# A change to a kernel

A Trainium2 kernel in raw Bass. Each change is traced through the code before it is run; then its result is given, and at the end why.

## The inputs

From the reference program:

~~~python
D_MODEL = 1024
BATCH = 1
SEQ = 512
DEPTH = 1
DEC_BATCH = 1
DEC_SEQ = 256
PAST_LEN = 128
D_MIX = D_MODEL
D_ATT = D_MIX // 2
D_CONV = D_MIX - D_ATT
ATT_HEAD_DIM = 64
N_ATT_HEADS = D_ATT // (2 * ATT_HEAD_DIM)
N_MAPS = 2 * N_ATT_HEADS
V_HEAD_DIM = 2 * ATT_HEAD_DIM
CONV_WIDTH = 3
D_IN = 3 * D_ATT + 3 * D_CONV
Q_BLOCK = 128
NUM_BUCKETS = 32
MAX_DISTANCE = 128
N_GROUPS = 4
EXPERTS_PER_GROUP = 4
N_EXPERTS = N_GROUPS * EXPERTS_PER_GROUP
TOP_K_IN_GROUP = 2
D_EXPERT = 256
PLE_DIM = 256
EPS = 1e-6
kernel_name = "hymba_diffattn_shortconv_hmoe_encoder"
_drawn_inputs = setup_inputs
def setup_inputs(seed: int = 0) -> dict:
    key = jax.random.key(seed)
    ks = jax.random.split(key, 26)
    f32 = jnp.float32
    nrm = lambda k, shape, s: jax.random.normal(k, shape, f32) * s
    gain = lambda k, shape: 1.0 + 0.02 * jax.random.normal(k, shape, f32)
    return {
        "x_prompt": nrm(ks[0], (BATCH, SEQ, D_MODEL), 1.0),
        "x_sample": nrm(ks[1], (DEC_BATCH, DEC_SEQ, D_MODEL), 1.0),
        "p_prompt": nrm(ks[2], (DEPTH, BATCH, SEQ, PLE_DIM), 1.0),
        "p_sample": nrm(ks[3], (DEPTH, DEC_BATCH, DEC_SEQ, PLE_DIM), 1.0),
        "norm_mix": gain(ks[4], (DEPTH, D_MODEL)),
        "w_in": nrm(ks[5], (DEPTH, D_MODEL, D_IN), D_MODEL ** -0.5),
        "q_norm": gain(ks[6], (DEPTH, ATT_HEAD_DIM)),
        "k_norm": gain(ks[7], (DEPTH, ATT_HEAD_DIM)),
        "lambda_q1": nrm(ks[8], (DEPTH, ATT_HEAD_DIM), 0.1),
        "lambda_k1": nrm(ks[9], (DEPTH, ATT_HEAD_DIM), 0.1),
        "lambda_q2": nrm(ks[10], (DEPTH, ATT_HEAD_DIM), 0.1),
        "lambda_k2": nrm(ks[11], (DEPTH, ATT_HEAD_DIM), 0.1),
        "attn_sub_norm": gain(ks[12], (DEPTH, V_HEAD_DIM)),
        "conv_w": nrm(ks[13], (DEPTH, CONV_WIDTH, D_CONV), CONV_WIDTH ** -0.5),
        "w_out": nrm(ks[14], (DEPTH, D_MIX, D_MODEL), D_MIX ** -0.5),
        "rel_bias": nrm(ks[15], (NUM_BUCKETS, N_MAPS), 0.1),
        "norm_ffn": gain(ks[16], (DEPTH, D_MODEL)),
        "w_group": nrm(ks[17], (DEPTH, D_MODEL, N_GROUPS), D_MODEL ** -0.5),
        "b_group": nrm(ks[18], (DEPTH, N_GROUPS), 0.01),
        "w_erouter": nrm(ks[19], (DEPTH, D_MODEL, N_EXPERTS), D_MODEL ** -0.5),
        "b_erouter": nrm(ks[20], (DEPTH, N_EXPERTS), 0.01),
        "w_gate_up": nrm(ks[21], (DEPTH, N_EXPERTS, D_MODEL, 2 * D_EXPERT), D_MODEL ** -0.5),
        "w_down": nrm(ks[22], (DEPTH, N_EXPERTS, D_EXPERT, D_MODEL), D_EXPERT ** -0.5),
        "w_ple_proj": nrm(ks[23], (DEPTH, PLE_DIM, D_MODEL), PLE_DIM ** -0.5),
        "w_ple_gate": nrm(ks[24], (DEPTH, D_MODEL, D_MODEL), D_MODEL ** -0.5),
        "ple_norm": gain(ks[25], (DEPTH, D_MODEL)),
    }
def setup_inputs(seed=0):
    import zlib
    import numpy as np
    out = dict(_drawn_inputs(seed))
    spreads = {}
    factors = {'q_norm': 3.594,
     'k_norm': 2.901,
     'lambda_k1': 8.0,
     'lambda_q2': 8.0,
     'attn_sub_norm': 4.706,
     'norm_ffn': 2.847,
     'b_group': 6.245,
     'b_erouter': 5.25,
     'ple_norm': 7.369}
    for name, (base, spread) in spreads.items():
        noise = np.random.default_rng([zlib.crc32(name.encode()), seed]).standard_normal(out[name].shape)
        drawn = base * np.exp(spread * noise) if base else spread * noise
        out[name] = __import__('jax').numpy.asarray(drawn.astype(out[name].dtype))
    for name, factor in factors.items():
        out[name] = (out[name] * factor).astype(out[name].dtype)
    return out
~~~

## The kernel

This version passes the check below. Parts that the changes do not touch are left out, as marked.

~~~python
from contextlib import ExitStack
import numpy as np
import concourse.bass as bass
from concourse import mybir
F32 = mybir.dt.float32
F32R = mybir.dt.float32r
F16 = mybir.dt.float16
I32 = mybir.dt.int32
U32 = mybir.dt.uint32
ALU = mybir.AluOpType
ACT = mybir.ActivationFunctionType
AX_X = mybir.AxisListType.X
P = 128
D = 1024
KD = D // P
SEQS = (512, 256)
TOK = sum(SEQS)
TILES = TOK // P
# ... lines 19 to 26 left out
G = 4
EPG = 4
E = G * EPG
# ... lines 30 to 33 left out
N = 512
ROUTES = G + E
PAIRS = 2 * TOK
# ... lines 37 to 42 left out
MOE_ORDER = list(range(E))
CONV_B, X_B, GATE_B, Q_B, K_B, V_B = range(6)
IN_UNITS, OUT_UNITS, PLE_UNITS, MOE_UNITS, FIN_UNITS = 24, 8, 2, 6, 8
OUT0 = IN_UNITS
PLE0 = OUT0 + OUT_UNITS
MOE0 = PLE0 + PLE_UNITS
# ... lines 49 to 55 left out
L_IOTA, L_TOK = 0, P
L_N = L_TOK + 2 * TILES
SETS = OVER_TILES + 2
C_N = C_SEQ + SETS
def constants():
    late = np.zeros((P, L_N), np.float32)
# ... lines 62 to 71 left out
    c[:, C_SEQ:C_N] = 1 + E * np.arange(1, SETS + 1)
    rel = np.arange(REL) - REL // 2
    n = np.abs(rel)
    starts = [1, 2, 3, 4, 5, 6, 7, 8, 12, 16, 23, 32, 46, 64, 91]
    bucket = sum((n >= s).astype(int) for s in starts) + np.where(rel > 0, BUCKETS // 2, 0)
# ... lines 77 to 83 stand in the diff
    y_dram = nc.dram_tensor("moe_rows", (PAIRS, D), F32, kind="Internal").ap()
    ctx = ExitStack()
    with ctx:
        base = 16512
        sizes = dict(W=WS * 8192, RAW=RS * 4096, A=49152, R1=12288, R2=12288, R3=12288, R4=12288,
# ... lines 89 to 93 left out
        def sb(name, shape, dt, region, off=0):
            return nc.alloc_sbuf_tensor_at(name, shape, dt, offset=at[region] + off)
        small = [0]
        def sm(name, n, dt=F32):
            t = sb(name, [P, n], dt, "S", small[0])
            small[0] += (4 * n + 31) // 32 * 32
            assert small[0] <= sizes["S"], small[0]
            return t
# ... lines 102 to 118 left out
        x2 = [sb(f"x2_{i}", [P, D], F32, "R3", 4096 * i) for i in range(TILES)]
# ... lines 120 to 146 left out
        pTs = [sb(f"p_T{i}", [P, 2, TOK], F32R, "R2", 6144 * i) for i in range(2)]
# ... lines 148 to 163 left out
        sg = sb("moe_silu", [P, DE], F32, "R1", 2048)
        act_t = sb("moe_act", [P, DE], F32, "R1", 3072)
# ... lines 166 to 171 stand in the diff
        outb = sb("out_tile", [P, D], F32, "R1", 8192)
        roff = [0]
        def rt(name, *shape, dt=F32):
            n = int(np.prod(shape))
# ... lines 176 to 190 left out
        r_ge = rt("r_ge", TILES, G)
        r_gs = rt("r_gs", TILES)
        r_e2 = rt("r_e2", TILES)
# ... lines 194 to 196 left out
        gain = sb("gain_row", [P, D], F32, "S", small[0])
# ... lines 198 to 200 left out
            t = sb(name, [P, *shape], dt, "S", small[0] + goff[0])
# ... lines 202 to 204 left out
        cl = gt("late_sb", L_N)
        r_gm, r_m1, r_m2 = gt("r_gm", TILES), gt("r_m1", TILES), gt("r_m2", TILES)
        r_O = gt("r_O", 2, TILES, E)
# ... lines 208 to 229 left out
        x_rstd, x_veps = sm("x_rstd", TILES), sm("x_veps", TILES)
        qk_ss = sm("qk_ss", 96)
        mn, Z, rz = (sm(n, 48) for n in ("mn", "Z", "rz"))
        ratio, o_ssq = sm("ratio", 24), sm("o_ssq", 24)
        x2_ssq = sm("x2_ssq", TILES)
# ... lines 235 to 240 stand in the diff
        bank = [ctx.enter_context(nc.psum_tensor(f"bank{i}", [P, N], F32)) for i in range(8)]
        def sem(name):
            return ctx.enter_context(nc.semaphore(name))
        c_ld = sem("consts_loaded")
        gain_ld = sem("gain_loaded")
        raw_ld = [sem(f"raw_loaded{i}") for i in range(RS)]
        more_ld = [sem(f"raw_more_loaded{i}") for i in range(6)]
        room_ld = [sem(f"raw_room_loaded{i}") for i in range(6)]
        x2_st = sem("x2_stored")
        hi_done, lo_done = sem("w_hi_done"), sem("w_lo_done")
        w_used = sem("w_unit_used")
        part_ld = [sem(f"part_loaded{j}") for j in range(4)]
# ... lines 253 to 255 left out
        pe_t = sem("pe_transposed")
        t_free = [sem(f"t_bank_free{i}") for i in range(4)]
# ... lines 258 to 264 stand in the diff
        pe_b, a_b, b_st = sem("pe_bias"), sem("act_bias"), sem("bias_stored")
        toep_ld = [sem(f"toep_loaded{i}") for i in range(HEADS)]
# ... lines 267 to 277 left out
        d_lg, a_g, a_e2, d_m, pe_rk, d_route = (sem(n) for n in (
            "dve_logits", "act_group_exp", "act_second_exp", "dve_masks", "pe_ranks", "dve_routed"))
        p_ld, a_p, d_p, pe_ple, a_ple = (sem(n) for n in (
# ... lines 281 to 287 stand in the diff
        pe_gu, a_si, d_act, pe_aT2, a_aT2, d_aT2, pe_y, a_y = (sem(n) for n in (
            "pe_gate_up", "act_silu", "dve_act", "pe_actT", "act_actT_hi", "dve_actT_lo",
            "pe_down", "act_y"))
        y_st = [sem(f"y_stored{i}") for i in range(2)]
        lp_ld = [sem(f"loop_w_loaded{i}") for i in range(6)]
        lp_hi, lp_lo, lp_used, lp_free, lp_done = (sem(n) for n in (
# ... lines 294 to 300 left out
        pk_ld = [sem(f"picked{i}") for i in range(2)]
        d_x3, pe_x3, a_x3, d_x3t, pe_g, a_g2, d_out = (sem(n) for n in (
            "dve_x3", "pe_x3T", "act_x3_hi", "dve_x3_lo", "pe_gate", "act_sigmoid", "dve_out",
# ... lines 304 to 309 stand in the diff
        def tk(i):
            return slice(i * P, (i + 1) * P)
# ... lines 312 to 325 left out
        def out_unit_used(eng, j):
            if j % 4 < 3:
                eng.wait_ge(w_used, 19 + (0, 1, 4, 5, 2, 6).index(j))
# ... lines 329 to 334 stand in the diff
        CONSUMED += [(LAST, 4), (LAST, 5)]
        STREAM = [u for u in CONSUMED if u[0] > 1] + [(LAST + 1, g) for g in range(FIN_UNITS)]
        AT = {u: k for k, u in enumerate(STREAM)}
# ... lines 338 to 362 left out
        def moe_hi(unit, sets=None):
            src, loaded, n = moe_raw(unit)
            if sets is None:
                nc.scalar.wait_ge(loaded, 16 * n)
            else:
                nc.scalar.wait_ge(lp_ld[unit[1]], sets * 16 + 16)
            w_free(nc.scalar, unit)
            nc.scalar.activation(W[:, WSLOT[unit], 0], src, ACT.Copy).then_inc(hi_done, 1)
        def moe_lo(unit):
            nc.vector.wait_ge(hi_done, MOE0 + AT[unit] + 1)
            slot = WSLOT[unit]
            nc.vector.tensor_tensor(W[:, slot, 1], moe_raw(unit)[0], f(W[:, slot, 0]),
                                    ALU.subtract).then_inc(lo_done, 1)
        def raw(u):
            return RAW[:, u % RS], raw_ld[u % RS], u // RS + 1
        def split_hi(u):
            src, loaded, n = raw(u)
            nc.scalar.wait_ge(loaded, 16 * n)
            nc.scalar.activation(W[:, u % WS, 0], src, ACT.Copy).then_inc(hi_done, 1)
        def split_lo(u):
            nc.vector.wait_ge(hi_done, u + 1)
            nc.vector.tensor_tensor(W[:, u % WS, 1], raw(u)[0], f(W[:, u % WS, 0]),
                                    ALU.subtract).then_inc(lo_done, 1)
# ... lines 386 to 416 left out
        def _(sp):
            def unit(src, u):
                dst, loaded, _ = raw(u)
                if u >= RS:
                    sp.wait_ge(lo_done, u - RS + 1)
                sp.dma_start(dst, src).then_inc(loaded, 16)
            def x_row(i):
# ... lines 424 to 427 left out
                sp.dma_start(xrow[i % 3][:], x[tk(i)]).then_inc(xrow_ld[i % 3], 16)
# ... lines 429 to 432 left out
            sp.dma_start(xTr[0][:, 0], xT[0, :, 0]).then_inc(part_ld[0], 16)
            unit(w_in[0], 0)
            sp.dma_start(xTr[0][:, 1], xT[0, :, 1]).then_inc(xrow_ld[2], 16)
            for j in range(1, 4):
                sp.dma_start(xTr[j][:], xT[j]).then_inc(part_ld[j], 16)
# ... lines 438 to 440 left out
            for u in range(4, PLE0):
# ... lines 442 to 445 left out
                if u == 8:
                    sp.wait_ge(a_b, 2)
# ... lines 448 to 453 stand in the diff
            sp.wait_ge(pe_acc, TILES * V_B + VP)
# ... lines 455 to 457 left out
            sp.dma_start(gain2[:], gains[1]).then_inc(gain2_ld, 16)
            def x_again(i):
                if i == 0:
                    sp.wait_ge(lo_done, PLE0 - 1)
                else:
                    sp.wait_ge(d_x2, 2 * i)
                sp.dma_start(xr[:], x[tk(i)]).then_inc(xr_ld, 16)
            def store_h2(i):
                if i < TILES - 1:
                    sp.wait_ge(d_h2, 2 * i + 2)
                    sp.dma_start(h2_dram[tk(i)], h2[i % 2][:]).then_inc(h_st[i % 2], 16)
                    return
                for half in range(2):
                    c = slice(half * N, (half + 1) * N)
                    sp.wait_ge(a_x2, TILES + 2 + half)
                    sp.dma_start(h2_dram[tk(i), c], h2_last[:, c]).then_inc(h_st[i % 2], 16)
# ... lines 474 to 476 left out
            def first_unit(j):
                sp.dma_start(first_raw[j][:], w_moe[E - 1, j]).then_inc(raw(MOE0 + j)[1], 16)
            def store_x2(i):
                sp.dma_start(x2_dram[tk(i)], x2[i][:]).then_inc(x2_st, 16)
            def moe_unit(unit):
                t, j = unit
                dst, loaded, _ = moe_raw(unit)
                if t > LAST:
                    src = w_gate[j]
                else:
                    src = w_moe[MOE_ORDER[t - 1], j]
                if t > 4:
                    last_use = (t - 3, j) if j < 6 else (t - 1, j - 6)
                    sp.wait_ge(lo_done, MOE0 + AT[last_use] + 1)
                sp.dma_start(dst, src).then_inc(loaded, 16)
# ... lines 492 to 505 left out
            for j in range(4, 6):
                sp.wait_ge(lo_done, MOE0 + j - RS + 1)
                sp.dma_start(RAW[:, (MOE0 + j) % RS], w_moe[E - 1, j]).then_inc(lp_ld[j], 16)
# ... lines 509 to 523 left out
            def set_unit(src, j):
                sp.dma_start(RAW[:, (MOE0 + j) % RS], src[j]).then_inc(lp_ld[j], 16)
# ... lines 526 to 547 left out
            for j in range(4, 6):
                moe_unit((3, j))
            for j in range(2, 4):
                moe_unit((5, j))
            for j in range(4, 6):
# ... lines 553 to 585 stand in the diff
                    sp.wait_ge(d_out, 2 * i + half + 1)
                    sp.dma_start(dst[:, c], outb[:, c]).then_inc(o_st[half], 16)
# ... lines 588 to 590 left out
        def _(pool):
# ... lines 592 to 594 left out
            def inv_root(ss, n, e):
                steps[0] += 1
                pool.tensor_scalar(ss, ss, e, None, ALU.add).then_inc(g_sum, 1)
# ... lines 598 to 600 left out
            pool.tensor_scalar(x_veps[:], x_rstd[:], EPS, EPS, ALU.add, ALU.mult).then_inc(g_xr, 1)
# ... lines 602 to 623 left out
            pool.tensor_scalar(x2_part[:], x2_part[:], EPS, None, ALU.add).then_inc(g_sum, 1)
# ... lines 625 to 627 left out
            pool.tensor_tensor(last, last, x2_part[:], ALU.add).then_inc(g_sum, 1)
            pool.wait_ge(g_sum, steps[0])
            pool.tensor_tensor(last, last, mhalf[:, 0:1], ALU.pow).then_inc(g_x2, 1)
            def fetch(buf, rows_, loaded):
                pool.indirect_dma_start(buf[:], None, h2_dram,
                                        bass.IndirectOffsetOnAxis(ap=rows_, axis=0),
                                        bounds_check=TOK - 1, oob_is_err=False).then_inc(loaded, 16)
# ... lines 635 to 662 left out
            fetch(xg[0], now_u[:], lp_xg)
            for i in range(2):
# ... lines 665 to 670 stand in the diff
                put(yb[0], now_d[:], lp_st)
                pool.wait_ge(lp_st, i * 16 + 16)
# ... lines 673 to 680 left out
            pool.sem_inc(lp_done, 1)
            for t in range(1, LAST + 1):
# ... lines 683 to 688 stand in the diff
            pool.wait_ge(a_ple, 3 * TILES)
            inv_root(e_ssq[:], TILES, EPS).then_inc(g_es, 1)
        @block.scalar
        def _(act):
            act.dma_start(colv[:, 0:15 + 2 * KD], cols).then_inc(gain_ld, 16)
            def x_hi(k):
                if k == 1:
                    act.wait_ge(xrow_ld[2], 16)
                elif k % 2 == 0:
                    act.wait_ge(part_ld[k // 2], 16)
# ... lines 699 to 711 left out
            act.wait_ge(gain_ld, 16)
            x_hi(0)
            act.wait_ge(raw_ld[0], 16)
            act.activation(W[:, 0, 0, 0], RAW[:, 0, 0], ACT.Copy).then_inc(a_xh, 1)
            x_hi_sample(0)
            x_hi(1)
            act.activation(W[:, 0, 0, 1], RAW[:, 0, 1], ACT.Copy).then_inc(hi_done, 1)
# ... lines 719 to 724 left out
            act.dma_start(cst[:], consts).then_inc(c_ld, 16)
            act.dma_start(halves16[:], counts).then_inc(c_ld, 16)
# ... lines 727 to 729 left out
            act.dma_start(hot_sb[:], hot).then_inc(c_ld, 16)
# ... lines 731 to 757 left out
            for b in range(6):
                for i in range(TILES if b < V_B else VP):
# ... lines 760 to 764 left out
                    elif b == X_B:
                        m = TJ[b] + i
                        act.wait_ge(pe_t, m + 1)
                        act.activation(uT[:, :, tk(i)], bank[3 + m % 4][:].rearrange(
                            "p (k t) -> p k t", k=4), ACT.Copy).then_inc(t_free[m % 4], 1)
# ... lines 770 to 887 left out
            act.activation(pTs[0][:], p_raw[:], ACT.Copy).then_inc(a_p, 1)
# ... lines 889 to 901 left out
            def ple_out(i):
                for half in range(2):
                    act.wait_ge(pe_ple, 2 * i + half + 1)
                    act.activation(ple[i][:, half * N:(half + 1) * N], bank[PLE_BANK[i][half]][:],
                                   ACT.Copy).then_inc(a_ple, 1)
# ... lines 907 to 912 left out
            act.activation(r_ge[:], r_ge[:], ACT.Exp).then_inc(a_g, 1)
            act.wait_ge(d_lg, 2)
            act.activation(r_e2[:], r_e2[:], ACT.Exp).then_inc(a_e2, 1)
# ... lines 916 to 932 left out
            def actT_hi(t):
                act.wait_ge(pe_aT2, t)
                out_actT_hi().then_inc(a_aT2, 1)
            def y_out(t):
                if t > 2:
                    act.wait_ge(y_st[t % 2], 16 * ((t - 1) // 2))
                elif t == 2:
                    act.wait_ge(lp_done, 1)
                for half in range(2):
                    act.wait_ge(pe_y, 2 * t - 1 + half)
                    act.activation(yb[t % 2][:, half], bank[4 + half][:], ACT.Copy).then_inc(a_y, 1)
            def loop_hi(i, j):
                act.wait_ge(lp_ld[j], i * 16 + 16)
                act.activation(W[:, WSLOT[1, j], 0], RAW[:, (MOE0 + j) % RS], ACT.Copy).then_inc(lp_hi, 1)
# ... lines 947 to 955 left out
            with act.Fori(0, n) as i:
# ... lines 957 to 962 left out
                act.activation(act32[:], bank[3][:, 0:DE].rearrange("p (k t) -> p k t", k=2),
                               ACT.Copy).then_inc(lp_aat, 1)
                loop_hi(i, 3)
                act.wait_ge(lp_free, i + 1)
                for half in range(2):
                    act.wait_ge(lp_y, i * 2 + (half + 1))
                    act.activation(yb[0][:, half], bank[4 + half][:], ACT.Copy).then_inc(lp_ay, 1)
# ... lines 970 to 972 left out
            for j in range(3):
                moe_hi((2, j))
# ... lines 975 to 985 stand in the diff
                        moe_hi((t + 1, 2), n if t == 3 else None)
                    actT_hi(t - 1)
                if t < LAST:
                    moe_hi((t + 1, 3), n if t == 3 else None)
                moe_hi((t, 4))
                silu(t)
                if t < LAST:
                    xT_hi(t + 1)
                moe_hi((t, 5))
                if t + 2 <= LAST:
# ... lines 996 to 1011 stand in the diff
            def ple_square(i):
                if i:
# ... lines 1014 to 1025 stand in the diff
                for half in range(2):
                    act.wait_ge(pe_g, 2 * i + half + 1)
                    if i >= 1:
                        act.wait_ge(d_out, 2 * (i - 1) + half + 1)
                    act.activation(sig[:, half * N:(half + 1) * N], bank[2 * (i % 2) + half][:],
                                   ACT.Sigmoid).then_inc(a_g2, 1)
        @block.vector
        def _(dve):
            steps = [0]
            def link(ins):
                steps[0] += 1
                ins.then_inc(dch, 1)
                dve.wait_ge(dch, steps[0])
# ... lines 1039 to 1049 left out
            dve.wait_ge(gain_ld, 16)
# ... lines 1051 to 1057 left out
            dve.tensor_tensor(W[:, 0, 1, 1], RAW[:, 0, 1], f(W[:, 0, 0, 1]),
                              ALU.subtract).then_inc(lo_done, 1)
# ... lines 1060 to 1079 left out
            def gate_mul(i):
# ... lines 1081 to 1084 left out
                dve.tensor_tensor(gc[i][:], tbank(m), convT[:, :, tk(i)], ALU.mult).then_inc(t_free[m % 4], 1)
# ... lines 1086 to 1110 left out
            def combine(w):
# ... lines 1112 to 1118 left out
                dve.scalar_tensor_tensor(out=s0, in0=s1, scalar=ratio[:, w:w + 1], in1=s0,
                                         op0=ALU.mult, op1=ALU.add).then_inc(d_a, 1)
# ... lines 1121 to 1124 left out
            for b in range(6):
                for i in range(TILES if b < V_B else VP):
# ... lines 1127 to 1134 left out
                    elif b in (Q_B, K_B):
# ... lines 1136 to 1142 left out
                        dve.reduce_sum(ss, sq_tmp[:].rearrange("p (m d) -> p m d", m=MAPS),
                                       AX_X).then_inc(d_ss, 1)
# ... lines 1145 to 1198 left out
            def x2_sum(i, half):
# ... lines 1200 to 1202 left out
                dve.tensor_tensor(x2[i][:, c], bank[1 + half][:], xr[:, c], ALU.add).then_inc(d_x2, 1)
# ... lines 1204 to 1214 left out
            def logits(i, b=7):
                dve.wait_ge(pe_r, i + 1)
                dve.wait_ge(g_x2, i + 1)
                ins = dve.scalar_tensor_tensor(out=r_lg[:, i], in0=bank[b][:, 0:ROUTES],
                                               scalar=x2_ssq[:, i:i + 1], in1=bias_row[:],
                                               op0=ALU.mult, op1=ALU.add)
# ... lines 1221 to 1226 stand in the diff
                                            bc(bank[b][:, 32:32 + E].unsqueeze(1), [2, E]), ALU.mult)
                ins.then_inc(d_r, 1)
            def tile_hots(i):
                dve.wait_ge(d_r, i + 2)
                link(dve.reduce_sum(t_rk[:], t_t[:], AX_X))
# ... lines 1232 to 1243 left out
                dve.tensor_tensor(t_rank_hot[:], bc(cl[:, L_IOTA:L_IOTA + P].unsqueeze(1), [2, P]),
                                  bc(t_md[:].unsqueeze(2), [2, P]), ALU.is_equal).then_inc(d_hot, 1)
# ... lines 1246 to 1251 left out
            def top(i, part):
# ... lines 1253 to 1268 left out
                else:
                    best(r_O[:, 1, i], r_lem[:], r_m2[:, i:i + 1])
                    dve.tensor_tensor(r_M[:, i], r_O[:, 0, i], r_O[:, 1, i], ALU.add).then_inc(d_m, 1)
# ... lines 1272 to 1277 left out
            for w in range(1, NI + 1):
# ... lines 1279 to 1293 left out
                    split_conv_lo(0)
                if w in SPLIT_AT:
# ... lines 1296 to 1302 stand in the diff
                if w < NI:
                    combine(w)
# ... lines 1305 to 1316 left out
            dve.tensor_tensor(pTs[1][:], p_raw[:], f(pTs[0][:]), ALU.subtract).then_inc(d_p, 1)
# ... lines 1318 to 1343 left out
            dve.tensor_tensor(p_hots[:], bc(cl[:, L_IOTA:L_IOTA + P].unsqueeze(1), [6, P]),
                              bc(p_rk[:].unsqueeze(2), [6, P]), ALU.is_equal).then_inc(d_hot, 1)
            dve.tensor_tensor(r_ge[:], r_lg[:, :, 0:G], bc(r_gm[:].unsqueeze(2), [TILES, G]),
                              ALU.subtract).then_inc(d_lg, 1)
            dve.tensor_tensor(r_e2[:], r_m2[:], r_m1[:], ALU.subtract).then_inc(d_lg, 1)
# ... lines 1349 to 1354 left out
            dve.tensor_tensor(src_u[:, main], val_f[:, main], sec_f[:, main], ALU.add).then_inc(d_tab, 1)
# ... lines 1356 to 1383 left out
            dve.tensor_scalar(trips[:], r_inc[:, E - 1:E], 1.0, None, ALU.add).then_inc(d_route, 1)
# ... lines 1385 to 1393 left out
            dve.tensor_tensor(q_hots[:], bc(cl[:, L_IOTA:L_IOTA + P].unsqueeze(1), [6, P]),
                              bc(p_md[:].unsqueeze(2), [6, P]), ALU.is_equal).then_inc(d_hot, 1)
# ... lines 1396 to 1411 left out
            def actT_lo(t):
                dve.wait_ge(a_aT2, t)
                out_actT_lo().then_inc(d_aT2, 1)
# ... lines 1415 to 1427 left out
            dve.tensor_tensor(src_u[:, over], val_f[:, over], sec_f[:, over], ALU.add).then_inc(d_tab, 1)
# ... lines 1429 to 1443 left out
            moe_lo((2, 0))
            moe_lo((2, 1))
            xT_lo(2)
            moe_lo((2, 2))
            moe_lo((2, 3))
# ... lines 1449 to 1455 stand in the diff
                    actT_lo(t - 1)
                if t < LAST:
                    moe_lo((t + 1, 3))
                moe_lo((t, 4))
                act_mul(t)
                if t < LAST:
                    xT_lo(t + 1)
                moe_lo((t, 5))
# ... lines 1464 to 1517 stand in the diff
                    c = slice(half * N, (half + 1) * N)
                    dve.wait_ge(a_g2, 2 * i + half + 1)
                    if i >= 1:
                        dve.wait_ge(o_st[half], 16 * i)
                    link(dve.scalar_tensor_tensor(out=outb[:, c], in0=sig[:, c],
                                                  scalar=e_ssq[:, i:i + 1], in1=ple[i][:, c],
# ... lines 1524 to 1529 stand in the diff
                for q in range(k):
                    ins = pe.transpose(out[:, q * P:(q + 1) * P], src[:, (first + q) * P:(first + q + 1) * P],
                                       ident)
                ins.then_inc(inc, 1)
# ... lines 1534 to 1573 left out
            def out_part(i, half, ks, hi, lo):
                for k in ks:
                    u = OUT0 + 4 * half + k // 2
                    if i == 0 and k % 2 == 0:
                        pe.wait_ge(lo_done, u + 1)
# ... lines 1579 to 1593 left out
            for u, i, ks in ([(0, i, (k,)) for k in range(2) for i in range(TILES)]
                             + [(u, i, (2 * u, 2 * u + 1)) for u in range(1, 4) for i in range(TILES)]):
                    for k in ks:
                        if i == 0:
                            pe.wait_ge(d_xl, 2 * k + 2)
                            if k > 0:
                                pe.wait_ge(lo_done, u + 1)
# ... lines 1601 to 1603 left out
                        h_, q = parts(i)
# ... lines 1605 to 1614 left out
            def project(b, i, ks):
# ... lines 1616 to 1618 left out
                h_, q = parts(i)
                for k in ks:
                    u = 4 * b + k // 2
                    if i == 0 and k % 2 == 0:
                        pe.wait_ge(lo_done, u + 1)
# ... lines 1624 to 1779 left out
            pe.wait_ge(d_hot, TILES - 1)
# ... lines 1781 to 1804 left out
            def unit_split(t, j):
                if t == 1:
                    pe.wait_ge(lp_lo, n * 4 + (j + 1))
                else:
                    pe.wait_ge(lo_done, MOE0 + AT[t, j] + 1)
# ... lines 1810 to 1816 left out
            def down(t):
# ... lines 1818 to 1825 left out
                pe.wait_ge(a_y, 2 * (t - 1))
# ... lines 1827 to 1829 left out
            def keep_clock(n, out, a, b):
                for _ in range(n):
                    pe.matmul(out, a, b, start=True, stop=True)
# ... lines 1833 to 1849 left out
            for t in range(1, LAST + 1):
# ... lines 1851 to 1858 left out
                if 1 < t < LAST:
# ... lines 1860 to 1873 stand in the diff
                if i >= 2:
# ... lines 1875 to 1880 stand in the diff
                        pe.wait_ge(lo_done, MOE0 + AT[LAST + 1, g] + 1)
                    w = W[:, WSLOT[LAST + 1, g]]
# ... lines 1883 to 1893 stand in the diff
    k, n = w.shape
    return np.ascontiguousarray(
        w.reshape(k // 256, 2, P, n // N, N).transpose(3, 0, 2, 1, 4).reshape(-1, P, 2, N))
def kernel(**inputs):
# ... lines 1898 to 1908 left out
    cst, hot, late = constants()
    data = {
# ... lines 1911 to 1926 left out
        "rows": np.broadcast_to(np.concatenate([
# ... lines 1928 to 1930 left out
        "consts": cst,
# ... lines 1932 to 1937 stand in the diff
    for name, arr in data.items():
        arr = np.ascontiguousarray(arr)
# ... lines 1940 to 1948 left out
~~~

## The check

Each version is built for the chip and then run in the instruction-level simulator with its race detector on. The run must end, and the outputs must be finite and agree with the reference within bounds. A version can fail by a data race, a semaphore race, a deadlock, NaN or inf, wrong values, a read of memory that it has not written, or a refusal by the build. The simulator fills memory that was never written with NaN and refuses most reads of bytes that still belong to an earlier tile.

## Change 1, to the kernel above

~~~diff
--- before.py
+++ after.py
@@ -77,7 +77,7 @@
     hot = (np.arange(BUCKETS)[:, None] == bucket[None, :]).astype(np.float32)
     return c, hot, late
 def build(nc, x, xT, pT, w_in, w_out, w_ple, w_moe, w_gate, w_route, gains, cols, rows, rel_bias,
-          consts, counts, hot, late, y_prompt, y_sample):
+          consts, counts, hot, late, zeros, y_prompt, y_sample):
     bias_dram = nc.dram_tensor("bias_table", (MAPS, REL), F32, kind="Internal").ap()
     h2_dram = nc.dram_tensor("h2_rows", (TOK, D), F32, kind="Internal").ap()
     x2_dram = nc.dram_tensor("x2_rows", (TOK, D), F32, kind="Internal").ap()
@@ -166,6 +166,8 @@
         yb = [sb("moe_y0", [P, 2, N], F32, "R1", 4096), sb("moe_y1", [P, 2, N], F32, "X")]
         ga = [sb("pick0_0", [P, D], F32, "A", 40960), sb("pick0_1", [P, D], F32, "A", 0)]
         gb = [sb("pick1_0", [P, D], F32, "A", 45056), sb("pick1_1", [P, D], F32, "A", 4096)]
+        late_hot = sb("late_rank_hot", [P, 2 * P], F32, "R2", 2048)
+        late_hotT = sb("late_rank_hotT", [P, 2, P], F32, "R2", 3072)
         x3T = [[sb(f"x3T{i}_{j}", [P, KD, P], F32R, "R2" if 2 * i + j < 3 else "R1",
                    4096 * ((2 * i + j) % 3)) for j in range(2)] for i in range(2)]
         sig = sb("sig", [P, D], F32, "R1", 4096)
@@ -235,6 +237,7 @@
         x2_part = sm("x2_part", 1)
         e_ssq = sm("e_ssq", TILES)
         wgt = sm("wgt", 2 * TILES)
+        late_rank, late_w = sm("late_rank", 2), sm("late_weight", 2)
         etab, ctab = sm("etab", SETS, I32), sm("ctab", SETS, I32)
         trips = sm("trips", 1, I32)
         r_lg = sb("r_lg", [P, TILES, ROUTES], F32, "A", 32256)
@@ -258,7 +261,6 @@
         pe_acc = sem("pe_projected")
         acc_free = [sem(f"acc_bank_free{i}") for i in range(3)]
         dch = sem("dve_steps")
-        ach = sem("act_steps")
         gch = sem("pool_steps")
         a_sq, d_ss, a_sd = sem("act_qk_square"), sem("dve_qk_sum"), sem("act_qk_std")
         a_lam = sem("act_lambda_exp")
@@ -281,7 +283,7 @@
             "p_loaded", "act_p_hi", "dve_p_lo", "pe_ple", "act_ple"))
         h_st = [sem(f"h2_stored{i}") for i in range(2)]
         late_ld, d_hot, pe_tab, d_tab, g_now = (sem(n) for n in (
-            "late_loaded", "dve_one_hots", "pe_slot_table", "dve_slot_table", "pool_tile_tokens"))
+            "late_and_zero_rows", "dve_one_hots", "pe_slot_table", "dve_slot_table", "pool_tile_tokens"))
         xg_ld = [sem(f"moe_x_loaded{i}") for i in range(2)]
         pe_xt, a_xt, d_xt = (sem(n) for n in (
             "pe_moe_xT", "act_moe_xT_hi", "dve_moe_xT_lo"))
@@ -304,6 +306,7 @@
             ))
         o_st = [sem(f"out_stored{i}") for i in range(2)]
         g_go = sem("pool_waits_over")
+        pe_late, a_late = (sem(n) for n in ("pe_late_hotT", "act_late_hotT"))
         g_sum, g_os, g_x2, g_es = (sem(n) for n in (
             "pool_sum_eps", "pool_o_std", "pool_x2_std", "pool_ple_std"))
         ident = cst[:, C_ID:C_ID + P]
@@ -329,6 +332,10 @@
             else:
                 eng.wait_ge(pe_wo, 2 * (TILES - 1) + 1 + j // 4)
         LAST = E - 1
+        LATE = MOE_ORDER[LAST - 2]
+        assert MOE_ORDER[LAST - 1] == LATE + 1
+        PICKS = (0, 1, 2, 0, 3, 4, 5)
+        PICK_OF = (0, 1, 2, 4, 5, 6)
         CONSUMED = [(1, j) for j in range(4)] + [(2, j) for j in range(4)] + [(1, 4), (1, 5)]
         for t_ in range(3, LAST + 1):
             CONSUMED += [(t_, j) for j in range(4)] + [(t_ - 1, 4), (t_ - 1, 5)]
@@ -448,6 +455,8 @@
                     sp.dma_start(bias_dram, bias_sb[:]).then_inc(b_st, 16)
                 if u == 20:
                     sp.dma_start(cl[:], late).then_inc(late_ld, 16)
+                    for j in range(2):
+                        sp.dma_start(y_dram[j * TOK:j * TOK + P], zeros).then_inc(late_ld, 16)
                     sp.wait_ge(b_st, 16)
                     sp.wait_ge(a_xq, TILES)
                     toeplitz(0)
@@ -553,33 +562,48 @@
                 sp.wait_ge(pe_y, j - 3)
                 moe_unit((4, j))
             for u in STREAM:
-                if u == (8, 0):
-                    sp.dma_start(gain[:], gains[2]).then_inc(gain_ld, 16)
-                if u[0] > 5 or u in ((5, 4), (5, 5)):
+                if (u[0] > 5 or u in ((5, 4), (5, 5))) and u[0] <= LAST:
                     moe_unit(u)
+            for g in range(4):
+                moe_unit((LAST + 1, g))
             def x2_again(i):
                 sp.wait_ge(lo_done, MOE0 + AT[(LAST - 1 if i < 4 else LAST), i] + 1)
                 sp.dma_start(x2[i][:], x2_dram[tk(i)]).then_inc(room_ld[i], 16)
-            def pick(i):
+            def pick(q):
+                i, b = PICKS[q], (q + 1) % 2
                 for j, buf in ((0, ga), (1, gb)):
-                    sp.dma_start(buf[i % 2][:], y_dram[j * TOK + i * P:j * TOK + (i + 1) * P]
-                                 ).then_inc(pk_ld[i % 2], 16)
+                    sp.dma_start(buf[b][:], y_dram[j * TOK + i * P:j * TOK + (i + 1) * P]
+                                 ).then_inc(pk_ld[b], 16)
             def pick_first(half):
                 c = slice(half * N, (half + 1) * N)
                 for j, buf in ((0, ga), (1, gb)):
-                    sp.dma_start(buf[0][:, c], y_dram[j * TOK:j * TOK + P, c]).then_inc(part_ld[half], 16)
-            for i in range(TILES):
-                x2_again(i)
+                    sp.dma_start(buf[1][:, c], y_dram[j * TOK:j * TOK + P, c]).then_inc(part_ld[half], 16)
+            x2_again(0)
+            sp.wait_ge(y_st[0], 16 * 6)
+            sp.wait_ge(y_st[1], 16 * 7)
+            sp.wait_ge(lp_done, 1)
+            sp.wait_ge(lo_done, MOE0 + AT[LAST - 1, 5] + 1)
+            for half in range(2):
+                pick_first(half)
+            for g in range(4, FIN_UNITS):
+                moe_unit((LAST + 1, g))
+            x2_again(1)
+            sp.wait_ge(d_hot, TILES)
+            sp.dma_start(gain[:], gains[2]).then_inc(gain_ld, 16)
             sp.wait_ge(y_st[0], 16 * 7)
             sp.wait_ge(y_st[1], 16 * 8)
-            sp.wait_ge(lp_done, 1)
-            for half in range(2):
-                pick_first(half)
             pick(1)
+            x2_again(2)
+            sp.wait_ge(pe_x3, 2)
+            pick(2)
+            for i in range(3, TILES):
+                x2_again(i)
+            sp.wait_ge(d_x3, 4)
+            pick(3)
             for i in range(TILES):
-                if i + 2 < TILES:
-                    sp.wait_ge(d_x3, 2 * (i + 1))
-                    pick(i + 2)
+                if i + 4 < len(PICKS):
+                    sp.wait_ge(d_x3, 2 * (i + 3))
+                    pick(i + 4)
                 dst = y_prompt[tk(i)] if i < PROMPT_TILES else y_sample[tk(i - PROMPT_TILES)]
                 for half in range(2):
                     c = slice(half * N, (half + 1) * N)
@@ -665,6 +689,7 @@
                 pool.wait_ge(gch, 3 + i)
                 gather_x(2 + i)
             n = pool.value_load(trips[0:1, 0:1], min_val=1, max_val=OVER_TILES + 1)
+            pool.wait_ge(late_ld, 48)
             with pool.Fori(0, n) as i:
                 pool.wait_ge(lp_ay, i * 2 + 2)
                 pool.sem_inc(g_go, 1)
@@ -683,6 +708,9 @@
                 if t + 3 <= LAST:
                     gather_x(t + 3)
                 pool.wait_ge(a_y, 2 * t)
+                if t == LAST - 1:
+                    for half in range(2):
+                        pool.wait_ge(part_ld[half], 48)
                 put(yb[t % 2], dst_u[:, t:t + 1], y_st[t % 2])
             pool.wait_ge(lp_xg, n * 16 + 32)
             pool.sem_inc(g_go, 1)
@@ -975,11 +1003,12 @@
             xT_hi(2)
             moe_hi((2, 3))
             silu(1)
+            moe_hi((3, 0))
+            moe_hi((3, 1))
             act.wait_ge(pe_aT2, 1)
             act.activation(act_first[:], bank[3][:, 0:DE].rearrange("p (k t) -> p k t", k=2),
                            ACT.Copy).then_inc(a_aT2, 1)
-            for j in range(3):
-                moe_hi((3, j))
+            moe_hi((3, 2))
             for t in range(2, LAST + 1):
                 if t > 2:
                     if t < LAST:
@@ -996,16 +1025,8 @@
                     moe_hi((t + 2, 0), n if t == 2 else None)
                     moe_hi((t + 2, 1), n if t == 2 else None)
                 y_out(t - 1)
-            actT_hi(LAST)
-            for g in range(4):
-                moe_hi((LAST + 1, g))
-            y_out(LAST)
-            for g in range(4, 6):
-                moe_hi((LAST + 1, g))
-            for g in range(6, FIN_UNITS):
-                moe_hi((LAST + 1, g))
-            def x3T_hi(i):
-                for half in range(2):
+            def x3T_hi(i, halves=(0, 1)):
+                for half in halves:
                     act.wait_ge(pe_x3, 2 * i + half + 1)
                     act.activation(x3T[i % 2][0][:, 4 * half:4 * half + 4], bank[6 + half][:].rearrange(
                         "p (k t) -> p k t", k=4), ACT.Copy).then_inc(a_x3, 1)
@@ -1014,12 +1035,24 @@
                     act.wait_ge(a_ple, 2 * TILES + i)
                 act.activation(ejunk[:], ple[i][:], ACT.Square, scale=D ** -0.5,
                                accum_out=e_ssq[:, i:i + 1]).then_inc(a_ple, 1)
+            act.wait_ge(pe_late, 1)
+            act.activation(late_hotT[:], bank[7][:, 0:2 * P].rearrange("p (e t) -> p e t", e=2),
+                           ACT.Copy).then_inc(a_late, 1)
+            actT_hi(LAST)
+            for g in range(2):
+                moe_hi((LAST + 1, g))
+            y_out(LAST)
+            for g in range(2, 4):
+                moe_hi((LAST + 1, g))
+            for half in range(2):
+                x3T_hi(0, (half,))
+                moe_hi((LAST + 1, 4 + half))
+            for g in range(6, FIN_UNITS):
+                moe_hi((LAST + 1, g))
             table(ACT.Sigmoid, 5)
-            for i in range(4):
+            for i in range(TILES):
                 ple_square(i)
-            x3T_hi(0)
-            for i in range(4, TILES):
-                ple_square(i)
+            act.wait_ge(y_st[0], 16 * 7)
             for i in range(TILES):
                 if i + 1 < TILES:
                     x3T_hi(i + 1)
@@ -1221,6 +1254,9 @@
                 if 2 <= i < TILES - 1:
                     link(ins)
                     ins = dve.tensor_tensor(slots[:], slots[:], bank[b][:, 64:64 + LEVELS * E], ALU.add)
+                if i == 1:
+                    link(ins)
+                    ins = dve.tensor_copy(late_rank[:], bank[b][:, 32 + LATE:34 + LATE])
                 if 1 <= i < TILES - 2:
                     link(ins)
                     ins = dve.tensor_tensor(t_t[:], r_O[:, :, i - 1],
@@ -1296,7 +1332,7 @@
                     split_conv_lo(SPLIT_AT[w])
                 if w in ROUTE_AT and ROUTE_AT[w]:
                     if ROUTE_AT[w] == 1:
-                        dve.wait_ge(late_ld, 16)
+                        dve.wait_ge(late_ld, 48)
                     tile_hots(ROUTE_AT[w] - 1)
                 if w in TOP_AT:
                     top(*TOP_AT[w])
@@ -1449,7 +1485,26 @@
             act_mul(1)
             for j in range(3):
                 moe_lo((3, j))
+            def late_hots():
+                dve.wait_ge(a_g, 1)
+                dve.wait_ge(a_e2, 1)
+                link(dve.reduce_sum(r_gs[:], r_ge[:], AX_X))
+                link(dve.scalar_tensor_tensor(out=wgt[:, 0:TILES], in0=r_e2[:], scalar=1.0, in1=r_gs[:],
+                                              op0=ALU.add, op1=ALU.mult))
+                link(dve.reciprocal(wgt[:, 0:TILES], wgt[:, 0:TILES]))
+                link(dve.tensor_tensor(wgt[:, TILES:2 * TILES], wgt[:, 0:TILES], r_e2[:], ALU.mult))
+                link(dve.tensor_scalar(late_w[:], r_O[:, 0, 0, LATE:LATE + 2], wgt[:, 0:1], None, ALU.mult))
+                link(dve.scalar_tensor_tensor(out=late_w[:], in0=r_O[:, 1, 0, LATE:LATE + 2],
+                                              scalar=wgt[:, TILES:TILES + 1], in1=late_w[:],
+                                              op0=ALU.mult, op1=ALU.add))
+                for e in range(2):
+                    ins = dve.tensor_scalar(late_hot[:, e * P:(e + 1) * P], cl[:, L_IOTA:L_IOTA + P],
+                                            late_rank[:, e:e + 1], late_w[:, e:e + 1],
+                                            ALU.is_equal, ALU.mult)
+                ins.then_inc(d_hot, 1)
             for t in range(2, LAST + 1):
+                if t == LAST:
+                    late_hots()
                 if t > 2:
                     if t < LAST:
                         moe_lo((t + 1, 2))
@@ -1464,54 +1519,59 @@
                 if t + 2 <= LAST:
                     moe_lo((t + 2, 0))
                     moe_lo((t + 2, 1))
-            actT_lo(LAST)
-            for g in range(2):
-                moe_lo((LAST + 1, g))
-            for g in range(2, FIN_UNITS):
-                moe_lo((LAST + 1, g))
-            def x3(i):
+            def x3_first(half):
+                if half == 0:
+                    dve.wait_ge(room_ld[0], 16 * 6)
+                dve.wait_ge(part_ld[half], 48)
+                h_ = slice(half * N, (half + 1) * N)
+                link(dve.scalar_tensor_tensor(out=ga[1][:, h_], in0=ga[1][:, h_], scalar=wgt[:, 0:1],
+                                              in1=x2[0][:, h_], op0=ALU.mult, op1=ALU.add))
+                dve.scalar_tensor_tensor(out=ga[1][:, h_], in0=gb[1][:, h_],
+                                         scalar=wgt[:, TILES:TILES + 1], in1=ga[1][:, h_],
+                                         op0=ALU.mult, op1=ALU.add).then_inc(d_x3, 1)
+            def x3(q):
+                i, b = PICKS[q], (q + 1) % 2
                 dve.wait_ge(room_ld[i], 16 * 6)
-                if i:
-                    dve.wait_ge(pk_ld[i % 2], 32 * (i // 2 + i % 2))
+                dve.wait_ge(pk_ld[b], 32 * ((q + 1) // 2))
                 for half in range(2):
-                    if i == 0:
-                        dve.wait_ge(part_ld[half], 48)
                     h_ = slice(half * N, (half + 1) * N)
                     for j, buf in ((0, ga), (1, gb)):
                         c = j * TILES + i
-                        ins = dve.scalar_tensor_tensor(out=x2[i][:, h_], in0=buf[i % 2][:, h_],
+                        ins = dve.scalar_tensor_tensor(out=x2[i][:, h_], in0=buf[b][:, h_],
                                                        scalar=wgt[:, c:c + 1], in1=x2[i][:, h_],
                                                        op0=ALU.mult, op1=ALU.add)
                         if j == 0:
                             link(ins)
                         else:
                             ins.then_inc(d_x3, 1)
-            def x3T_lo(i):
-                for half in range(2):
+            def x3T_lo(i, halves=(0, 1)):
+                for half in halves:
                     dve.wait_ge(a_x3, 2 * i + half + 1)
                     dve.tensor_tensor(x3T[i % 2][1][:, 4 * half:4 * half + 4],
                                       bank[6 + half][:].rearrange("p (k t) -> p k t", k=4),
                                       f(x3T[i % 2][0][:, 4 * half:4 * half + 4]),
                                       ALU.subtract).then_inc(d_x3t, 1)
-            dve.wait_ge(a_g, 1)
-            dve.wait_ge(a_e2, 1)
-            link(dve.reduce_sum(r_gs[:], r_ge[:], AX_X))
-            link(dve.scalar_tensor_tensor(out=wgt[:, 0:TILES], in0=r_e2[:], scalar=1.0, in1=r_gs[:],
-                                          op0=ALU.add, op1=ALU.mult))
-            link(dve.reciprocal(wgt[:, 0:TILES], wgt[:, 0:TILES]))
-            link(dve.tensor_tensor(wgt[:, TILES:2 * TILES], wgt[:, 0:TILES], r_e2[:], ALU.mult))
             def ple_gain(i):
                 dve.wait_ge(a_ple, 2 * TILES + i + 1)
                 link(dve.tensor_tensor(ple[i][:], ple[i][:], gain[:], ALU.mult))
+            x3_first(0)
+            actT_lo(LAST)
+            x3_first(1)
+            for g in range(4):
+                moe_lo((LAST + 1, g))
+            for half in range(2):
+                x3T_lo(0, (half,))
+                moe_lo((LAST + 1, 4 + half))
+            for g in range(6, FIN_UNITS):
+                moe_lo((LAST + 1, g))
+            x3(1)
+            x3T_lo(1)
+            x3(2)
             dve.wait_ge(gain_ld, 32)
-            ple_gain(0)
-            x3(0)
-            x3T_lo(0)
             for i in range(TILES):
-                if i + 1 < TILES:
-                    x3(i + 1)
-                    x3T_lo(i + 1)
-                    ple_gain(i + 1)
+                ple_gain(i)
+                if i == 0:
+                    x3(3)
                 if i == 0:
                     dve.wait_ge(g_es, 1)
                 for half in range(2):
@@ -1524,6 +1584,10 @@
                                                   op0=ALU.mult, op1=ALU.mult))
                     dve.tensor_tensor(outb[:, c], outb[:, c], x2[i][:, c],
                                       ALU.add).then_inc(d_out, 1)
+                if i + 2 < TILES:
+                    x3T_lo(i + 2)
+                if i + 4 < len(PICKS):
+                    x3(i + 4)
         @block.tensor
         def _(pe):
             def turn(out, src, k, inc, first=0):
@@ -1860,14 +1924,29 @@
                     turn_x(t + 1)
                 if t > 1:
                     down(t - 1)
+            pe.wait_ge(d_hot, TILES)
+            turn(bank[7], late_hot, 2, pe_late)
             turn_act(LAST)
             down(LAST)
             def turn_x3(i):
                 for half in range(2):
-                    pe.wait_ge(d_x3, 2 * i + half + 1)
-                    if i >= 1:
-                        pe.wait_ge(d_x3t, 2 * (i - 1) + half + 1)
+                    pe.wait_ge(d_x3, 2 * PICK_OF[i] + half + 1)
+                    pe.wait_ge(d_x3t, 2 * (i - 1) + half + 1)
                     turn(bank[6 + half], x2[i], 4, pe_x3, 4 * half)
+            def turn_first(half):
+                pe.wait_ge(d_x3, half + 1)
+                pe.wait_ge(a_late, 1)
+                pe.wait_ge(a_y, 2 * (LAST - 1))
+                out = bank[6 + half]
+                for q in range(4):
+                    k = slice((4 * half + q) * P, (4 * half + q + 1) * P)
+                    pe.matmul(out[:, tk(q)], ga[1][:, k], ident, start=(q == 0), stop=False)
+                    pe.matmul(out[:, tk(q)], yb[0][:, half, tk(q)], late_hotT[:, 0], start=False, stop=False)
+                pe.wait_ge(a_y, 2 * LAST - 1 + half)
+                for q in range(4):
+                    ins = pe.matmul(out[:, tk(q)], yb[1][:, half, tk(q)], late_hotT[:, 1],
+                                    start=False, stop=(q == 3))
+                ins.then_inc(pe_x3, 1)
             def gate(i, half):
                 if half == 0:
                     pe.wait_ge(d_x3t, 2 * i + (2 if i else 1))
@@ -1875,6 +1954,8 @@
                     pe.wait_ge(a_g2, 2 * (i - 2) + half + 1)
                 for k in range(KD):
                     g = 4 * half + k // 2
+                    if i == 0 and half == 1 and k == 4:
+                        turn_x3(1)
                     if i == 0 and half == 0 and k == 4:
                         pe.wait_ge(d_x3t, 2)
                     if i == 0 and k % 2 == 0:
@@ -1883,11 +1964,11 @@
                     ins = three(bank[2 * (i % 2) + half][:], x3T[i % 2][0][:, k], x3T[i % 2][1][:, k],
                                 w[:, 0, k % 2], w[:, 1, k % 2], k == 0, k == KD - 1)
                 ins.then_inc(pe_g, 1)
-            keep_clock(36, bank[0][:], pTs[0][:, 0, 0:P], pTs[0][:, 0, 0:N])
-            turn_x3(0)
+            for half in range(2):
+                turn_first(half)
             for i in range(TILES):
                 gate(i, 0)
-                if i + 1 < TILES:
+                if i + 1 < TILES and i:
                     turn_x3(i + 1)
                 gate(i, 1)
 def units(w):
@@ -1932,6 +2013,7 @@
         "counts": np.stack([np.triu(np.ones((P, P)), 1), np.ones((P, P))], axis=1).astype(np.float16),
         "hot": hot,
         "late": late,
+        "zeros": np.zeros((P, D), np.float32),
     }
     nc = _bacc.Bacc("TRN2", target_bir_lowering=False, num_devices=1)
     arrays, args = {}, {}
~~~

### Trace

**Step 1, the hunks.**
- `build` gains `zeros`.
- `late_hot` (R2 2048..3072) and `late_hotT` (R2 3072..4096) are new.
- `late_rank` and `late_w` are new in S.
- `ach` goes; `pe_late` and `a_late` come.
- `LATE`, `PICKS` and `PICK_OF` are defined.
- SP zeroes rows 0..127 and 768..895 of `y_dram` on `late_ld`. It also moves the gain load, the final raw units, the picks and the `x2` reloads.
- Pool waits `late_ld` 48, and `part_ld` 48 before put 14.
- ACT moves `moe_hi` of (3,0) and (3,1), adds the `late_hotT` copy, reorders its tail and waits `y_st[0]` 112.
- DVE adds the rank copy, `late_hots` and `x3_first`, and reorders its tail.
- PE adds the turn in bank 7 and `turn_first` in banks 6 and 7, moves `turn_x3(1)` and drops the last `keep_clock`.
- The host passes a zero array.

**Step 2, which experts are late.** `LAST` = 15. `MOE_ORDER[13]` = 13, so `LATE` = 13, and `MOE_ORDER[14]` = 14, so the assert holds. t=14 is expert 13 in `yb[0]`; t=15 is expert 14 in `yb[1]`. `turn_first` uses `yb[0]` with `late_hotT[:, 0]` and `yb[1]` with `[:, 1]`, so the indices match.

**Step 3, does the early pick see exactly the other experts?** `y_st[0]` counts t=2,4,..: 96 means through t=12. `y_st[1]` counts t=1,3,..: 112 means through t=13. `lp_done` covers the loop. Put 14 waits for both `part_ld` at 48, which is 16 from `xTr` plus two picks of 16, and put 15 follows it on Pool. No late row is read or raced. Unstored rows hold zeros, written before the first put by `pool.wait_ge(late_ld, 48)`. All three DMAs on `late_ld` are awaited at 48 in the printed waits, so partial counts do no harm.

**Step 4, the algebra.** `late_hot[token, slot]` is the weight where iota equals rank. A token not routed there has `late_w` 0. Tile 0 ranks stay below 128, so these tokens sit in the main set. Transposed, it is [slot, token]; `yb.T @ late_hotT` is [feature, token], and `ga[1].T @ ident` has the same layout. Is the rank zero-based against iota? `counts` uses `triu(...,1)`, an exclusive count, and `t_t` reads the same columns 32.. for tile i-1 at i=1. Could an empty slot's `yb` row be NaN and poison the product? That depends on `src_u` for empty slots; those lines are left out.

**Step 5, written bits.** In bank 6, q=0 starts: it clears the bank's bits and overwrites columns 0..127. The `yb[0]` product then adds. q=1 with start False finds clear bits and overwrites, then adds. The `yb[1]` products add everywhere. The Trainium skill's PSUM page gives this idiom for groups on disjoint columns with one `first_mm`. All operands are F32 in SBUF.

**Step 6, bank 7 for the hot transpose.** PE waits `d_hot` 6. Increments: `t_t` is formed for i=1..3, giving three `tile_hots`; `p_hots` and `q_hots` make five, agreeing with the old wait `TILES - 1`; `late_hots` is the sixth. `xT_lo(15)` precedes it on DVE, so reads of x transposes have ended. Whether `gate_up(15)` uses bank 7 stands in left-out lines. `turn_first` waits `a_late` before reusing bank 7.

**Step 7, R2 overlap.** `x3T[0][0]` covers R2 0..4096. Half 0 writes 0..2048, clear of `late_hotT`. Half 1 writes 2048..4096 after `pe_x3` 2, when both `turn_first` calls have finished. The `pTs[0]` read by the dropped `keep_clock` ended at byte 2048. Other R2 tenants during MoE are left out.

**Step 8, gain over `cl` and `r_O`.** These share bytes. The load formerly ran at (8,0); now `sp.wait_ge(d_hot, TILES)` holds it until `late_hots`, their last reader, has completed. DVE waits `gain_ld` 32 before `ple_gain`.

**Step 9, pick buffers.** `pk_ld[0]` serves q=1,3,5 with waits 32, 64, 96; `pk_ld[1]` serves q=2,4,6 with waits 32, 64, 96. Pick 2 reuses `ga[1]` after `pe_x3` 2. Pick 3 reuses `ga[0]` after `d_x3` 4; picks 4, 5, 6 follow 6, 8, 10. The first load into A 0..8192 waits for the lo split of (14,5). Pick 1 into A 40960 follows `y_st[1]` 128, which needs `down(15)` and hence all the t=15 weights. `turn_x3(3)` waits 2*4+1 = 9 and 10, the increments of q=4.

**Step 10, deadlock in the tail.** DVE `x3_first(0)` needs `part_ld[0]`. SP reaches it with needs of at most (14,5) lo and store 13, all earlier. `actT_lo(15)` follows, then `down(15)`, then `y_out(15)`, whose `y_st[1]` wait is 112. Then `turn_first(0)` sees `a_y` 29. ACT's `x3T_hi(0,(0,))` follows `y_out(15)`. Units (16,4) and (16,5) are split before DVE `x3(1)`; `gate(0,1)` uses them for k 0..3, then runs `turn_x3(1)`, then waits for (16,6), split before `x3(1)`. No cycle there.

**Step 11, a middle trip and the last.** At i=1, ACT `x3T_hi(2)` waits `turn_x3(2)`, after `gate(1,0)`, which waits `d_x3t` 4 from before the DVE loop. DVE at i=0 ends with `x3T_lo(2)` and `x3(4)`; `turn_x3(3)` after `gate(2,0)` finds `d_x3` 10. `x3(6)` at i=2 needs pick 6, which SP issues after `d_out` 4. At i=4 and i=5 DVE only outputs. Each trip resolves.

**Step 12, sharing in R1.** `sig` covers `yb[0]`. `act.wait_ge(y_st[0], 16 * 7)` covers the store, and `pe_g` 1 follows PE's reads. `x3T[1][1]` at R1 0 is written after `pe_x3` 3, past `turn_act(15)` and `down(15)`.

**Step 13, `x2[0]`.** `x3_first` only reads it; `x3(3)` updates it before the output add. The linked `outb` instruction stands between them on the in-order queue and its wait precedes the add.

**Step 14, the early ACT move.** (3,0) and (3,1) now precede the `pe_aT2` 1 wait. The steady loop likewise issues (t+2,0) and (t+2,1) before `actT_hi(t)`; the `hi_done` order stays that of `STREAM`. The `w_free` body is left out.

**Step 15, space and names.** S grows by 64 bytes; the total cannot be formed. No printed line still uses `ach`.

**Step 16, weighing.** No printed line yields a fault. The riskiest access is the early read of `y_dram` tile 0, closed by `pool.wait_ge(part_ld[half], 48)` and the zero rows. What remains is unseen: bank 7's tenant, R2's tenants and the empty slots. The forecast is a pass.

Verdict before the run: it passes the check (chance of passing: 77 in 100).

### Result

The version passed the check. It also gave the right result on a Trainium2 chip.

## Why change 1 passed

A near version failed with a data race:

~~~text
RaceCondition: Single-core race (core 0)
WRITE(pick0_1_172) without proper synchronization with prior op READ(w_raw_more4_143) which is DVE instruction #667, but this WRITE is only synchronized with DVE instructions through #665. The current op is SDMA packets on HWDGE queue of SP (qSPDynamicHW) engines 0,1,2,3,4,5,6,7,8,9,10,11,12,13,14,15 (#175 on engine 0).
Prior Instruction I-3692 : DVE TensorTensor wait:S[w_hi_done]>=115 out=[dt.float32r@w_split_49_set+9216:[[16384, 128], [1, 1024]]] in=[dt.float32@w_raw_more4_143_set:[[1024, 128], [1, 1024]], dt.float32@w_split_49_set+8192:[[16384, 128], [1, 1024]]] op=AluOpType.subtract  update:S[w_lo_done]++1
[cut]
~~~

From that version to this one:

~~~diff
--- before.py
+++ after.py
@@ -583,4 +583,5 @@
             sp.wait_ge(y_st[1], 16 * 7)
             sp.wait_ge(lp_done, 1)
+            sp.wait_ge(lo_done, MOE0 + AT[LAST - 1, 5] + 1)
             for half in range(2):
                 pick_first(half)
@@ -1940,10 +1941,10 @@
                 for q in range(4):
                     k = slice((4 * half + q) * P, (4 * half + q + 1) * P)
-                    pe.matmul(out[:, tk(q)], ga[1][:, k], ident, start=True, stop=False)
+                    pe.matmul(out[:, tk(q)], ga[1][:, k], ident, start=(q == 0), stop=False)
                     pe.matmul(out[:, tk(q)], yb[0][:, half, tk(q)], late_hotT[:, 0], start=False, stop=False)
                 pe.wait_ge(a_y, 2 * LAST - 1 + half)
                 for q in range(4):
                     ins = pe.matmul(out[:, tk(q)], yb[1][:, half, tk(q)], late_hotT[:, 1],
-                                    start=False, stop=True)
+                                    start=False, stop=(q == 3))
                 ins.then_inc(pe_x3, 1)
             def gate(i, half):
~~~

The tightest place is the early first pick. `ga[1]` is `sb("pick0_1", [P, D], F32, "A", 0)`, and the near version's message shows those bytes still being read as `w_raw_more4` by a DVE subtract with `w_hi_done>=115`. With MOE0 = 34 and AT[(14,4)] = 80, `MOE0 + AT[unit] + 1` is 115, so the read is the lo split of unit (14,4). SP was ordered only with DVE through #665, while the read is #667.

The added `sp.wait_ge(lo_done, MOE0 + AT[LAST - 1, 5] + 1)` is 34 + 81 + 1 = 116. It covers (14,4) and (14,5) before `pick_first`. The earlier wait in `x2_again(0)` reaches only 105, and the `y_st` waits speak of stores through set 13. The rule comes from the message and the code: a DMA must wait for the last compute reader, on another engine, of the bytes it overwrites.

The second differing place is `start=(q == 0)`. By the Trainium skill's PSUM page, `first_mm` clears the whole bank's written bits over the quadrants. With `start=True` on every q, the `yb[1]` products would overwrite columns 0..383 instead of adding. On a chip that is likely wrong values; the message stops at the race, so it is not run.

The version also gave the right result on the chip.

The trace in hindsight. Step 9 decided it: "waits for the lo split of (14,5)" is the line that removes the near version's race. Step 5 closed the other differing place. Step 16 ranked the `y_dram` read as riskiest; the near version's fault lay instead in the SBUF bytes of `ga[1]`.

Step 11 is false in "At i=4 and i=5 DVE only outputs": `ple_gain(4)` and `ple_gain(5)` run there too. It changes no order.

Steps 4, 6, 7 and 14 left doubts on unseen lines (empty slots, bank 7, R2 tenants, `w_free`). The two runs settle that none broke this version, not why. Step 4's "these tokens sit in the main set" also rests on left-out table code.

To carry over. When a load is moved earlier into a region that also holds staged weights, compute the semaphore value of the last split that reads those bytes and compare it with every wait before the load. Where column groups of one PSUM bank and quadrant are revisited later, check that no matmul there after the first sets start until they are done.
